# A change to a kernel

A Trainium2 kernel in raw Bass. Each change is traced through the code before it is run; then its result is given, and at the end why.

## The inputs

From the reference program:

~~~python
D_MODEL = 1024
BATCH = 1
SEQ = 1024
DEPTH = 1
MIX_WIDTH = D_MODEL
PLE_DIM = 256
DA_WIDTH = MIX_WIDTH // 2
DA_HEADS = 4
DA_V_DIM = DA_WIDTH // DA_HEADS
DA_HEAD_DIM = DA_V_DIM // 2
ROT_DIM = DA_HEAD_DIM // 4
ROPE_THETA = 500000.0
Q_BLOCK = 128
HG_WIDTH = MIX_WIDTH - DA_WIDTH
HG_HEADS = 4
HG_KEY_DIM = HG_WIDTH // HG_HEADS
HG_VAL_DIM = HG_WIDTH // HG_HEADS
CHUNK = 64
D_FF = 2816
CONV_WIDTH = 3
EPS = 1e-6
IN_SPLIT_SIZES = (
    DA_HEADS * 2 * DA_HEAD_DIM,
    DA_HEADS * 2 * DA_HEAD_DIM,
    DA_HEADS * DA_V_DIM,
    HG_HEADS * HG_KEY_DIM,
    HG_HEADS * HG_KEY_DIM,
    HG_HEADS * HG_KEY_DIM,
    HG_HEADS * HG_VAL_DIM,
    HG_HEADS * HG_VAL_DIM,
)
IN_COLS = sum(IN_SPLIT_SIZES)
IN_SPLIT_POINTS = tuple(int(c) for c in np.cumsum(IN_SPLIT_SIZES)[:-1])
HEAD_DIM = 64
CONV_HEADS = 4
ATTN_HEADS = 8
SGU_HEADS = 4
CONV_W = CONV_HEADS * HEAD_DIM
ATTN_W = ATTN_HEADS * HEAD_DIM
SGU_W = SGU_HEADS * HEAD_DIM
D_MIX = CONV_W + ATTN_W + SGU_W
def setup_inputs(seed=0):
    out = dict(first_inputs(seed))
    for name, value in second_inputs(seed + 1).items():
        if name != "x":
            out[name + "_2"] = value
    return out
def setup_inputs(seed=0):
    import zlib
    import numpy as np
    out = dict(_drawn_inputs(seed))
    spreads = {}
    factors = {'lam_q1': 64.0,
     'hg_lb_gamma': 3.104,
     'ffn_conv_b': 5.149,
     'norm_ple_g': 6.537,
     'q_norm_g_2': 5.144,
     'k_norm_g_2': 7.132,
     'sgu_norm_g_2': 6.376,
     'sgu_b_2': 4.696,
     'norm3_g_2': 36.358}
    for name, (base, spread) in spreads.items():
        noise = np.random.default_rng([zlib.crc32(name.encode()), seed]).standard_normal(out[name].shape)
        drawn = base * np.exp(spread * noise) if base else spread * noise
        out[name] = jnp.asarray(drawn.astype(out[name].dtype))
    for name, factor in factors.items():
        out[name] = (out[name] * factor).astype(out[name].dtype)
    return out
~~~

## The kernel

This version passes the check below. Parts that the changes do not touch are left out, as marked.

~~~python
import itertools
from contextlib import ExitStack
import numpy as np
import concourse.bass as bass
from concourse import mybir
F32 = mybir.dt.float32
F32R = mybir.dt.float32r
I32 = mybir.dt.int32
ALU = mybir.AluOpType
ACT = mybir.ActivationFunctionType
AX_X = mybir.AxisListType.X
P = 128
T = 1024
HALF = 512
KT = 8
FT = 22
FT2 = 32
PT = 2
# ... lines 19 to 22 left out
HEADS = 4
# ... lines 24 to 45 left out
U_DA = 0
U_HG = U_DA + 3 * HEADS
U_OUT = U_HG + 5 * HEADS
U_OUTH = U_OUT + KT
U_PLE = U_OUTH + KT
# ... lines 51 to 54 left out
U_SU = U_CV1 + 3
U_OUT2 = U_SU + 2
U_PLE2 = U_OUT2 + KT
# ... lines 58 to 71 left out
Q_MIX, Q_FFN, Q_PLE, Q_1, Q_2, Q_3 = range(0, 6 * KT, KT)
H_MIX, H_PLE, H_1, H_3 = range(0, 4 * KT, KT)
E_A22, E_S1, E_S3, E_A11, E_S2, E_A12, E_S4 = range(7)
B_OF = ("T4", "T1", "T3", "B11", "T2", "B21", "B22")
BANK = (0, 1, 2, 3, 4, 3, 4)
BANK_FIRST = (0, 4, 1, 6, 5, 6, 5)
PRE = 5
# ... lines 79 to 84 stand in the diff
        self.entry0, self.full0, self.pair0, self.group0 = entry0, full0, pair0, group0
        self.n_pairs = groups * pairs
        self.first_due, self.second_due = DUE[turn]
        self.full = 7 * self.n_pairs + 2 * KT * groups
        self.kinds = []
        for q in range(self.n_pairs):
# ... lines 91 to 100 left out
        self.before = [max([m for m in range(n) if self.slot[m] == self.slot[n]], default=None)
                       for n in range(self.entries)]
    def begins(self, q):
        return q % self.pairs == 0 and q > 0
    def place(self, e):
        return self.slot[e - self.entry0]
# ... lines 107 to 109 left out
    def entry(self, q, i):
        return self.entry0 + self.index["pair", q, i]
    def down_entry(self, g, c):
        return self.entry0 + self.index["down", g, c]
    def emb_entry(self, v, h):
        return self.entry0 + self.index["emb", v, h]
    def done(self, q, i):
        return self.full0 + 7 * q + i + 1 + 2 * KT * self.downs_before(q, i)
    def down_done(self, g, n):
        pairs = 7 * self.pairs * (g + 1) + (PRE if g + 1 < self.groups else 0)
        return self.full0 + pairs + 2 * KT * g + n + 1
# ... lines 121 to 124 left out
def first_loads(ff, q, g=None, c=None):
    before = 0 if ff is FF1 else FF1.n_pairs + 2 * FF1.groups
# ... lines 127 to 129 left out
    groups = 0 if q == 0 else (q - 1) // ff.pairs
    return before + q + 1 + 2 * groups
DUE = ((E_S3, E_A11), (E_A22, E_S1))
FF1 = Plan(0, G1, 2, 0, 0, 0, 0, (1, 3, 0, 2), (2, 3, 0, 1), 19)
FF2 = Plan(1, G2, 1, FF1.entries, FF1.full, FF1.n_pairs, G1, (0, 2, 1, 3), (0, 1, 2, 3), 13)
# ... lines 135 to 137 left out
def half_no(u, hf):
    return 2 * u + hf + 1
# ... lines 140 to 142 left out
def filling(u0, n, slots, nk=KT, first=0, end=None):
# ... lines 144 to 183 left out
def bass_two_blocks(nc, io):
    ctx = ExitStack()
    with ctx:
        def at(name, cols, off, dt=F32, parts=P):
            shape = [parts, *cols] if isinstance(cols, tuple) else [parts, cols]
            return nc.alloc_sbuf_tensor_at(name, shape, dt, offset=SBUF_BASE + off)
        def sem(name):
            return ctx.enter_context(nc.semaphore(name))
        KB = 1024
        a_hi = at("a_hi", (KT, T), 0, F32R)
# ... lines 194 to 198 left out
        w_raw = at("w_raw", (2, T), 160 * KB)
        w_hi = at("w_hi", (2, T), 168 * KB, F32R)
        w_lo = at("w_lo", (2, T), 176 * KB, F32R)
        rstd = at("rstd", T, 184 * KB)
        TMP = 188 * KB
        pad_a = at("pad_a", (2, 1032), TMP)
        sq = at("sq", (2, 1032), TMP)
        c_buf = at("c_buf", T, TMP + 8256)
        ss = at("ss", T, TMP + 8256 + 4096)
# ... lines 208 to 221 left out
        S0 = 64 * KB
        xpart = [at(f"part{k}", T, (16 + 4 * k if k < 4 else 32 + 4 * k) * KB) for k in range(KT)]
# ... lines 224 to 281 left out
        gv = at("gv", (2, T), S0 + 20 * KB)
        gu = at("gu", (2, T), TMP)
        gvt = at("gvt", (2, KT, P), S0 + 48 * KB)
# ... lines 285 to 293 stand in the diff
        fsq2 = at("fsq2", (2, T), S0 + 8 * KB)
        fss = at("fss", (2, T), S0 + 48 * KB)
        class Operands:
            def __init__(self, name, places, hidden):
                self.comb = [[at(f"{name}_comb{n}{j}", (4, HALF), pl[n] * KB, F32R) for n in range(2)]
                             for j, pl in enumerate(places)]
                self.stage = [at(f"{name}_stage{j}", (4, HALF), pl[1] * KB) for j, pl in enumerate(places)]
                self.lower = [[at(f"{name}_lower{n}{j}", T, pl[2 + n] * KB, F32R) for n in range(2)]
                              for j, pl in enumerate(places)]
                self.first = [[at(f"{name}_first{n}{j}", HALF, pl[4 + n] * KB, F32R) for n in range(2)]
                              for j, pl in enumerate(places)]
                self.hidden = [[at(f"{name}_hid{n}{t}", T, hidden[n][t] * KB, F32R) for t in range(NB)]
                               for n in range(2)]
            def block(self, name, j, low):
                if name == "B11":
                    return self.first[j][low][:, :]
                if name in ("B21", "B22"):
# ... lines 311 to 320 stand in the diff
        pad = at("pad", 1032, TMP)
        uv = at("uv", (2, HALF), TMP + 4128)
        uv_row = uv[:, :, :].rearrange("p a b -> p (a b)")
        conv = at("conv", T, TMP + 8256 + 4096)
        def ring(tile, r):
            return tile[:, r // 2, r % 2 * HALF:(r % 2 + 1) * HALF]
# ... lines 327 to 333 left out
        w_in = [sem(f"w_in{s}") for s in range(2)]
        w_hi_done = sem("w_hi_done")
        w_split = sem("w_split")
        acc_full = sem("acc_full")
        acc_free = sem("acc_free")
        x_in = [sem(f"x_in{k}") for k in range(KT)]
        x_out = sem("x_out")
        out_done = sem("out_done")
        h_hi = sem("h_hi")
        h_lo = sem("h_lo")
        sq_ready = sem("sq_ready")
        ss_ready = sem("ss_ready")
# ... lines 346 to 419 left out
        e_hi_done = sem("e_hi_done")
        e_lo = sem("e_lo")
        f_full = sem("f_full")
# ... lines 423 to 427 left out
        t_lo = sem("t_lo")
# ... lines 429 to 431 left out
        hid_ready = sem("hid_ready")
        hid_sq = sem("hid_sq")
        hid_hi = sem("hid_hi")
        hid_lo = sem("hid_lo")
        f_hi = sem("f_hi")
        f_lo = sem("f_lo")
        p_in = sem("p_in")
        p_hi = sem("p_hi")
        p_lo = sem("p_lo")
        pg_sig = sem("pg_sig")
        lam_ready = sem("lam_ready")
        g_ready = sem("g_ready")
        ho_mm = sem("ho_mm")
# ... lines 445 to 457 left out
        def _(sp_):
# ... lines 459 to 509 left out
            def weights(name, u0, n, cols=(T, T), first=0, skip=0):
                src = io[name]
                def load(i, s, u):
                    sp_.wait_ge(w_split, u - 1)
                    sp_.dma_start(w_raw[:, s, 0:cols[s]],
                                  src[bass.ds(2 * i + s + skip, 1), :, 0:cols[s]].rearrange("u p n -> (u p) n")
                                  ).then_inc(w_in[s], 16)
# ... lines 517 to 534 stand in the diff
                elif i == 0:
                    sp_.wait_ge(s_ready, 4 * (n - 1) + 3)
                elif i == 1:
                    sp_.wait_ge(s_ready, 4 * (n - 1) + 4)
                elif i == 2:
                    sp_.wait_ge(e_lo, ff.entry(q - 1, E_S3) + 1)
                else:
                    sp_.wait_ge(e_lo, ff.entry(q - 1, E_A22) + 1)
# ... lines 543 to 548 stand in the diff
                if c == 0 and ff.group0 + g:
                    sp_.wait_ge(e_lo, (ff.down_entry(g - 1, 2) if g else FF1.down_entry(G1 - 1, 2)) + 1)
                elif c == 1 and last and ff.begins(q):
                    sp_.wait_ge(e_lo, ff.down_entry(g - 1, 3) + 1)
                elif c == 1:
                    sp_.wait_ge(s_ready, 4 * (ff.pair0 + q) + 3)
                elif c >= 2:
                    sp_.wait_ge(e_lo, ff.down_entry(g, c - 2) + 1)
                src = io[name][g, :, c * HALF:(c + 1) * HALF]
                if c % 2:
                    sp_.dma_start(quarter[0], src).then_inc(quarter_in[0], 16)
                else:
                    sp_.dma_start(chunk[:, :], src).then_inc(chunk_in, 16)
            def load_emb(ff, name, v, h):
                if v:
                    sp_.wait_ge(e_lo, ff.emb_entry(0, h) + 1)
                elif h:
                    sp_.wait_ge(e_lo, ff.entry(ff.n_pairs - 1, E_A22) + 1)
                    sp_.wait_ge(s_ready, 4 * (ff.pair0 + ff.n_pairs - 1) + 1)
                else:
                    sp_.wait_ge(e_lo, ff.entry(ff.n_pairs - 1, E_S3) + 1)
# ... lines 570 to 579 stand in the diff
                    if ff.begins(q):
                        load_chunk(ff, second, g - 1, 0)
                    if q + 1 < ff.n_pairs:
                        load_quarter(ff, first, q + 1, 3)
                        load_quarter(ff, first, q + 1, 2)
# ... lines 585 to 598 stand in the diff
                    load_emb(ff, emb_name, 1, h)
                for u in range(u0, u0 + 2):
                    sp_.wait_ge(e_lo, (ff.emb_entry(1, 1) if u > u0 else ff.down_entry(ff.groups - 1, 3)) + 1)
                    sp_.dma_start(w_raw[:, u % 2, :], io[emb_name][NE + u - u0]).then_inc(w_in[u % 2], 16)
            feed_forward_weights(FF1, "w_gu", "w_dn", "p", "w_ple", U_PLE)
            weights("w_ple", U_PLE, KT, first=1, skip=NE)
# ... lines 605 to 610 left out
        def _(pool):
# ... lines 612 to 618 left out
            def split(u0, n, cols=(T, T)):
# ... lines 620 to 640 left out
                else:
                    with pool.Fori(0, n // 2, 1) as i:
                        for s in range(2):
                            one_unit(u0 + 2 * i + s, s, u0 // 2 + i, False)
            def sums_of_squares(q, k):
                pool.wait_ge(sq_ready, q + k + 1)
                if k:
                    pool.wait_ge(ss_ready, q + k)
# ... lines 649 to 675 stand in the diff
                        pool.wait_ge(quarter_in[i], 16 * (n + 2 * ff.turn + 1))
# ... lines 677 to 722 stand in the diff
            mm = nc.tensor.matmul
            def k_step(u, hf, k, s, hi, lo, nk, bank=None, free=None):
                bank = hf if bank is None else bank
                if k == 0 and hf == 0:
                    pe.wait_ge(w_split, u + 1)
                if k == 0 and free is not None:
                    pe.wait_ge(acc_free, free)
                elif k == 0 and bank == hf and not (isinstance(u, int) and half_no(u, hf) <= 2):
                    pe.wait_ge(acc_free, half_no(u, hf) - 2)
                cols = slice(hf * HALF, hf * HALF + HALF)
                wh, wl = w_hi[:, s, k * P:(k + 1) * P], w_lo[:, s, k * P:(k + 1) * P]
# ... lines 734 to 756 left out
            def gated_half(u, hf, k):
# ... lines 758 to 762 left out
                cols = slice(hf * HALF, hf * HALF + HALF)
                wh, wl = w_hi[:, u % 2, k * P:(k + 1) * P], w_lo[:, u % 2, k * P:(k + 1) * P]
# ... lines 765 to 798 left out
            def product_step(ff, of, q, i, j, bank, start, stop, done):
                r = ff.place(ff.entry(q, i))
                w = slice(j * P, (j + 1) * P)
                wh, wl = ring(w_hi, r)[:, w], ring(w_lo, r)[:, w]
                hi, lo = of.block(B_OF[i], j, 0), of.block(B_OF[i], j, 1)
                mm(ps[:, bank, :], wh, hi, start=start, stop=False, skip_group_check=True)
                mm(ps[:, bank, :], wh, lo, start=False, stop=False, skip_group_check=True)
                last = mm(ps[:, bank, :], wl, hi, start=False, stop=stop, skip_group_check=True)
                if done:
                    last.then_inc(f_full, 1)
# ... lines 809 to 823 left out
            def downward(ff, of, g):
                for c in range(4):
                    r = ff.place(ff.down_entry(g, c))
                    pe.wait_ge(e_lo, ff.down_entry(g, c) + 1)
                    for t in range(2):
                        for hf in range(2):
# ... lines 830 to 833 left out
                            cols = slice(hf * HALF, (hf + 1) * HALF)
                            for k in range(NB):
# ... lines 836 to 838 left out
                                wh, wl = ring(w_hi, r)[:, w], ring(w_lo, r)[:, w]
# ... lines 840 to 843 left out
                            last.then_inc(f_full, 1)
            def embed(ff, v):
                n = ff.pair0 + ff.n_pairs - 1
                for h in range(2):
                    r = ff.place(ff.emb_entry(v, h))
                    pe.wait_ge(e_lo, ff.emb_entry(v, h) + 1)
                    for t in range(2):
                        for hf in range(2):
# ... lines 852 to 854 left out
                            else:
                                pe.wait_ge(f_read, 7 * n + 5)
                            if e == KT:
# ... lines 858 to 883 stand in the diff
                product(ff, of, 0, 5)
                pe.wait_ge(acc_free, half_no(u_last, 1))
                st_bcast(n_stat, 1, 2)
                product(ff, of, 0, 6)
                for q in range(1, ff.n_pairs):
                    for i in range(7):
                        if i == PRE and ff.begins(q):
                            downward(ff, of, q // ff.pairs - 1)
                        product(ff, of, q, i)
                embed(ff, 0)
                downward(ff, of, ff.groups - 1)
                embed(ff, 1)
# ... lines 896 to 1257 left out
        def _(dve):
# ... lines 1259 to 1266 left out
            def col(name, j=0, n=1):
                return vec[:, bass.ds(VEC[name] + j, n)]
# ... lines 1269 to 1282 left out
            def prep(q, k, gain, xk, h):
                dve.wait_ge(h_hi, h + k + 1)
                stt(a_lo[:, k, :], xk, gain, a_hi[:, k, :].bitcast(F32), ALU.mult,
                    ALU.subtract).then_inc(h_lo, 1)
                dve.wait_ge(sq_ready, q + k + 1)
                if q + k:
                    dve.wait_ge(ss_ready, q + k)
                tt(ss[:, :], ss[:, :], sq[:, k % 2, 0:T], ALU.add).then_inc(ss_ready, 1)
# ... lines 1291 to 1396 left out
            def low(h, t, m):
                dve.wait_ge(qk_high, 4 * h + 2 * (1 - t) + m + 1)
                r, o = slice(64 * m, 64 * m + 64), slice(64 * (1 - m), 64 * (1 - m) + 64)
                hi = (dkk if t else dqs)[h % 2][m][r, :].bitcast(F32)
                ins = tt(dkl[h % 2][r, :] if t else dqs[h % 2][m][o, :], dq[h % 2][r, t, :], hi, ALU.subtract)
                if m:
                    ins.then_inc(qk_low, 1)
# ... lines 1404 to 1470 left out
            for h in range(HEADS):
# ... lines 1472 to 1482 left out
                def decay_pairs(l):
                    src, first = decays(l)
# ... lines 1485 to 1517 left out
                def decay(l, g):
                    hs, n = 1 << l, HALF >> (l + 1)
                    src, first = decays(l)
# ... lines 1521 to 1590 left out
            def staged(of, jj, gain):
# ... lines 1592 to 1599 left out
                stt(t4, b[:, 0:HALF], g4, t2, ALU.mult, ALU.subtract).then_inc(t_stage, 1)
            def lows(of, which, jj, gain):
                k, k4 = jj, jj + KPAIR
                t0 = 3 * (KPAIR * which + jj)
                dve.wait_ge(t_hi, t0 + 1)
                stt(of.first[jj][1][:, :], x[:, k, 0:HALF], col(gain, k), of.first[jj][0][:, :].bitcast(F32),
                    ALU.mult, ALU.subtract).then_inc(t_lo, 1)
                dve.wait_ge(t_hi, t0 + 2)
                stt(of.lower[jj][1][:, :], x[:, k4, :], col(gain, k4), of.lower[jj][0][:, :].bitcast(F32),
                    ALU.mult, ALU.subtract).then_inc(t_lo, 1)
# ... lines 1610 to 1615 stand in the diff
                    step(stt(x[:, k, :], x[:, k, :], col("final", k), rstd[:, :], ALU.mult, ALU.mult))
                nc.vector.memset(ss[:, :], 0.0).then_inc(ss_zero, 1)
                dve.wait_ge(xf_ready, 2)
# ... lines 1619 to 1626 stand in the diff
                    elif n in (1, 3):
                        staged(of, n // 2, gain)
                    elif n == 5:
                        dve.wait_ge(b_free, 1)
                        staged(of, 2, gain)
# ... lines 1632 to 1637 stand in the diff
                dve.wait_ge(f_full, ff.down_done(g, n))
                tt(x[:, u, c], ps[:, 5 + (2 * KT * (ff.group0 + g) + n) % 3, :], x[:, u, c],
                   ALU.add).then_inc(x_add, 1)
            def last_down(ff, h, gain):
                g = ff.groups - 1
                def low(k):
                    dve.wait_ge(h_hi, h + k + 1)
                    stt(a_lo[:, k, :], x[:, k, :], col(gain, k), a_hi[:, k, :].bitcast(F32), ALU.mult,
                        ALU.subtract).then_inc(h_lo, 1)
                dve.wait_ge(hid_lo, NB * (ff.group0 + g) + NB)
                nc.vector.memset(ss[:, :], 0.0).then_inc(ss_zero, 1)
# ... lines 1649 to 1672 left out
            def hidden_low(of, n, k, src):
                dve.wait_ge(hid_hi, n + 1)
                tt(of.hidden[1][k][:, :], src, of.hidden[0][k][:, :].bitcast(F32), ALU.subtract).then_inc(hid_lo, 1)
# ... lines 1676 to 1681 left out
            nc.vector.memset(ss[:, :], 0.0).then_inc(ss_zero, 1)
            for n in range(KT):
                k = KORD[n]
                dve.wait_ge(acc_free, half_no(U_OUT + n, 1))
                add_to_x(U_OUTH + n, k, xpart[n], 2 * (n % 2))
                dve.wait_ge(acc_free, half_no(U_OUTH + n, 1))
                if n % 2:
                    staged(of1, n // 2, "norm_ffn")
# ... lines 1690 to 1695 stand in the diff
            def gated_tile(q):
                n = 7 * q
                bk = BANK if q else BANK_FIRST
                gate = pad[:, 1:T + 1]
                some = adds(FF1, q)
# ... lines 1701 to 1791 left out
            def weights(p, n, hh):
                _, _, w, masked = SEGS[n]
                s = NSEG * p + n
                a = sa[:, 2 * (s % 2) + hh, 0:w]
                dve.wait_ge(sa_done, 2 * s + hh + 1)
                if masked:
                    step(tt(a[:, w - P:w], a[:, w - P:w], ctri[:, :], ALU.mult))
                dve.wait_ge(scanned, 2 * s + hh + 1)
                if s >= 2:
                    dve.wait_ge(sw_tr, 2 * (s - 2) + hh + 1)
                top = T if masked else T - SEGS[n - 1][2]
                tt(sw[:, 2 * (s % 2) + hh, 0:w], a, srem[:, hh, top - w + 1:top + 1],
                   ALU.mult).then_inc(sw_ready, 1)
# ... lines 1805 to 1906 left out
        def _(act):
            def av(out, in_, f, **kw):
                return nc.scalar.activation(out, in_, f, **kw)
# ... lines 1910 to 1917 left out
            def col(name, j=0, n=1):
                return vec[:, VEC[name] + j:VEC[name] + j + n]
            def dcol(name, j=0, n=1):
                return der[:, DER[name] + j:DER[name] + j + n]
            def prep(q, k, gain, xk):
                av(a_hi[:, k, :], xk, ACT.Copy, scale=gain).then_inc(h_hi, 1)
                if q + k >= 2:
                    act.wait_ge(ss_ready, q + k - 1)
                av(sq[:, k % 2, 0:T], xk, ACT.Square).then_inc(sq_ready, 1)
# ... lines 1927 to 2041 left out
            for h in range(HEADS):
# ... lines 2043 to 2077 left out
                act.wait_ge(acc_free, half_no(u + 4, 1))
                av(hg[:, :], hg[:, :], ACT.Silu).then_inc(silu_done, 1)
                act.wait_ge(ho_mm, h + 1)
                av(mix[:, HEADS + h, :], banks(6), ACT.Copy).then_inc(ho_out, 1)
                act.wait_ge(ho_out, h + 1)
                av(hkd_flat, mix[:, HEADS + h, :], ACT.Square).then_inc(o_sq, 1)
            st_sqrt(N_HG + HEADS - 1, 8)
            def rounded(first, last, m):
                act.wait_ge(mix_ready, m)
                for k in range(first, last):
                    av(b_hi[:, k, :], mix[:, k, :], ACT.Copy).then_inc(f_hi, 1)
            def load_x(source):
# ... lines 2090 to 2098 stand in the diff
                    act.wait_ge(ss_ready, q + n - 1)
                av(sq[:, n % 2, 0:T], x[:, KORD[n], :], ACT.Square).then_inc(sq_ready, 1)
            def highs(of, jj, gain):
                av(of.first[jj][0][:, :], x[:, jj, 0:HALF], ACT.Copy, scale=col(gain, jj)).then_inc(t_hi, 1)
                av(of.lower[jj][0][:, :], x[:, jj + KPAIR, :], ACT.Copy, scale=col(gain, jj + KPAIR)).then_inc(t_hi, 1)
            def output_weights_high(u, cols):
                act.wait_ge(w_split, u)
                act.wait_ge(w_in[u % 2], 16 * (u // 2 + 1))
                act.wait_ge(acc_full, half_no(u - 2, 1))
                av(w_hi[:, u % 2, 0:cols], w_raw[:, u % 2, 0:cols], ACT.Copy).then_inc(w_hi_done, 1)
# ... lines 2109 to 2118 stand in the diff
                av(emb[k][:, hf * HALF:(hf + 1) * HALF], ps[:, 2 * (e // KT) + e % 3, :], ACT.Copy).then_inc(e_out, 1)
            def entry_high(ff, e):
                if e >= ff.entry0 + ff.entries:
# ... lines 2122 to 2124 left out
                if before is not None:
                    held, a, b = ff.kinds[before]
                    if held == "pair":
                        act.wait_ge(f_full, ff.done(a, b))
                    elif held == "down":
                        act.wait_ge(f_full, ff.down_done(a, 4 * b + 3))
# ... lines 2131 to 2133 left out
                if kind == "emb":
                    act.wait_ge(quarter_in[2 + i], 16 * ff.emb_loads(q))
                    src = quarter[2 + i]
                elif kind == "down" and i % 2:
                    act.wait_ge(quarter_in[0], 16 * first_loads(ff, None, q, i))
                    src = quarter[0]
                elif kind == "down":
                    act.wait_ge(chunk_in, 16 * (2 * (ff.group0 + q) + i // 2 + 1))
                    src = chunk[:, :]
                elif i == E_A11:
                    act.wait_ge(quarter_in[0], 16 * first_loads(ff, q))
                    src = quarter[0]
                elif i == E_A12:
                    act.wait_ge(quarter_in[1], 16 * (n + 1))
                    src = quarter[1]
                elif i == E_A22:
                    act.wait_ge(quarter_in[3], 16 * (n + 2 * ff.turn + 1))
                    src = quarter[3]
                elif i == E_S3:
                    act.wait_ge(s_ready, 4 * n + 2)
                    src = quarter[2]
                else:
                    act.wait_ge(s_ready, 4 * n + {E_S1: 1, E_S2: 3, E_S4: 4}[i])
                    src = asum[:, :]
# ... lines 2158 to 2174 left out
            def squared_high(q, k):
                n = FF1.n_pairs + NB * q + k
                src = uv_row if k else pad[:, 0:T]
                act.wait_ge(hid_ready, n + 1)
                av(src, src, ACT.Square).then_inc(hid_sq, 1)
                act.wait_ge(hid_sq, NB * q + k + 1)
                av(of2.hidden[0][k][:, :], src, ACT.Copy).then_inc(hid_hi, 1)
            def feed_forward(ff, first_part, second_part, n_stat):
                for q in range(ff.n_pairs):
                    for i in range(7):
                        if i == PRE and ff.begins(q):
                            for c in range(4):
                                entry_high(ff, ff.down_entry(q // ff.pairs - 1, c) + 4)
                        if q and i == ff.first_due:
                            first_part(q - 1)
                        if q and i == ff.second_due:
# ... lines 2191 to 2198 stand in the diff
                        if q == 0 and i == E_A12:
                            keep_rstd(n_stat + 1, 2)
            def last_down(ff, q, gain, u0):
                e = ff.down_entry(ff.groups - 1, 0)
# ... lines 2203 to 2214 stand in the diff
                av(w_hi[:, 1, :], w_raw[:, 1, :], ACT.Copy).then_inc(w_hi_done, 1)
            output_weights_high(U_OUTH, HALF)
            mix_high(KT - 1, mg_hi[3][:, :])
            output_weights_high(U_OUTH + 1, HALF)
# ... lines 2219 to 2239 stand in the diff
            leave_embedding(0, 1)
            gelu(n_last)
            leave_embedding(0, 2)
            leave_embedding(0, 3)
            entry_high(FF1, FF1.down_entry(G1 - 1, 2))
# ... lines 2245 to 2383 left out
            entry_high(FF2, FF2.entry0 + 1)
            highs(of2, 2, "norm2")
            combined_high(of2, 1, 2)
            act.wait_ge(acc_full, half_no(U_OUT2 + KT - 1, 1))
            entry_high(FF2, FF2.entry0 + 2)
# ... lines 2389 to 2397 stand in the diff
            leave_embedding(1, 0)
            leave_embedding(1, 1)
            squared_high(n_last, 1)
            for n in range(2, KT):
                leave_embedding(1, n)
# ... lines 2403 to 2432 left out
def kernel(**inputs):
# ... lines 2434 to 2440 left out
    def cols(a, n):
# ... lines 2442 to 2449 left out
    vecs = {
# ... lines 2451 to 2454 left out
        "qn": cols(np.tile(v["q_norm_g_2"][0], 2), 1), "kn": cols(np.tile(v["k_norm_g_2"][0], 2), 1),
# ... lines 2456 to 2469 left out
    arrays["w_mix"] = tiles(v["w_in"][0], order)
    kord = list(KORD)
    arrays["w_out"] = np.concatenate([tiles(v["w_out"][0][:HALF], kord), tiles(v["w_out"][0][HALF:], kord)], 0)
# ... lines 2473 to 2494 left out
    io = {k: nc.dram_tensor(f"in_{k}", a.shape, mybir.dt.from_np(a.dtype), kind="ExternalInput").ap()
          for k, a in arrays.items()}
    io["out"] = nc.dram_tensor("out_x", (P, KT, T), F32, kind="ExternalOutput").ap()
# ... lines 2498 to 2501 left out
~~~

## The check

Each version is built for the chip and then run in the instruction-level simulator with its race detector on. The run must end, and the outputs must be finite and agree with the reference within bounds. A version can fail by a data race, a semaphore race, a deadlock, NaN or inf, wrong values, a read of memory that it has not written, or a refusal by the build. The simulator fills memory that was never written with NaN and refuses most reads of bytes that still belong to an earlier tile. The race detector takes semaphore waits and drains, with what follows from them, as order. Queue order serves between TensorE's matmuls and transposes, except in the row-tile case below; on another engine it does not order a compute instruction's write after an earlier compute instruction's read, whatever the distance. It also counts as data races, when nothing orders them, two engines on one PSUM bank and 32-partition quadrant, reads included; two matmuls from different row tiles of one tiling mode into one bank and quadrant; and two Pool instructions in which different Q7 cores both read or both write the same 16 partitions, the cores being counted from each operand's start partition. A wait on an engine's compute instruction covers its earlier compute instructions. Most reads of SBUF or PSUM bytes last written under another tensor's name are refused, padding included.

## Change 1, to the kernel above

~~~diff
--- before.py
+++ after.py
@@ -79,6 +79,7 @@
 COMB = {"T4": 0, "T1": 1, "T3": 2, "T2": 3}
 KORD = (0, 4, 1, 5, 2, 6, 3, 7)
 KPAIR = KT // 2
+SQ_POOL = (4, 6)
 class Plan:
     def __init__(self, turn, groups, pairs, entry0, full0, pair0, group0, order, late_order, switch):
         self.turn, self.groups, self.pairs = turn, groups, pairs
@@ -285,9 +286,9 @@
         gw = at("gw", (4, P), S0 + 32 * KB)
         gb = at("gb", (2, P), S0 + 34 * KB)
         gmask = at("gmask", P, S0 + 35 * KB)
-        p_raw = at("p_raw", (PT, T), S0 + 32 * KB)
+        p_raw = [at(f"p_raw{k}", T, S0 + o * KB) for k, o in enumerate((32, 56))]
         e_hi = at("e_hi", (PT, T), S0 + 40 * KB, F32R)
-        e_lo_ = at("e_lo_", (PT, T), S0 + 32 * KB, F32R)
+        e_lo_ = [at(f"e_lo_{k}", T, S0 + o * KB, F32R) for k, o in enumerate((32, 56))]
         emb = [at(f"emb{k}", T, S0 + 4 * k * KB) for k in range(KT)]
         fsq = at("fsq", (2, T), S0 + 40 * KB)
         rstd_f = at("rstd_f", T, S0 + 60 * KB)
@@ -311,10 +312,10 @@
                     c = HALF * (name == "B22")
                     return self.lower[j][low][:, c:c + HALF]
                 return self.comb[j][low][:, COMB[name], :]
-        of1 = Operands("fa", ((0, 8, 32, 36, 40, 42), (16, 24, 76, 44, 84, 86), (48, 104, 120, 92, 124, 126),
+        of1 = Operands("fa", ((0, 8, 32, 36, 40, 42), (120, 24, 76, 44, 84, 86), (48, 104, 16, 92, 20, 22),
                               (56, 96, 64, 68, 72, 74)), ((88, 80), (112, 116)))
-        of2 = Operands("fb", ((0, 8, 16, 20, 24, 26), (28, 36, 44, 48, 52, 54), (56, 64, 72, 76, 96, 98),
-                              (104, 120, 80, 84, 100, 102)), ((88, 92), (112, 116)))
+        of2 = Operands("fb", ((0, 8, 16, 20, 24, 26), (28, 36, 44, 48, 52, 54), (56, 96, 72, 76, 64, 66),
+                              (104, 120, 80, 84, 68, 70)), ((88, 92), (112, 116)))
         quarter = [w_raw[:, i // 2, i % 2 * HALF:(i % 2 + 1) * HALF] for i in range(4)]
         chunk = at("chunk", HALF, TMP + 8256 + 2048)
         asum = at("asum", HALF, TMP + 8256)
@@ -517,18 +518,11 @@
                 with sp_.Fori(first, n // 2, 1) as i:
                     for s in range(2):
                         load(i, s, u0 + 2 * i + s)
-            weights("w_mix", U_DA, U_OUT, first=(3 * HEADS + 4) // 2)
-            for k in range(2 * KT):
-                u = U_OUT + k
-                sp_.wait_ge(w_split, u - 1)
-                sp_.dma_start(w_raw[:, u % 2, 0:HALF], io["w_out"][k]).then_inc(w_in[u % 2], 16)
-                if k == 1:
-                    sp_.wait_ge(acc_full, half_no(U_OUT - 1, 1))
-                    for j in range(KT):
-                        sp_.dma_start(xpart[j][:, :], io["x"][:, KORD[j], :]).then_inc(x_in[j], 16)
             def load_quarter(ff, name, q, i):
                 n = ff.pair0 + q
-                if q == 0:
+                if q == 0 and i % 2 and ff.turn == 0:
+                    sp_.wait_ge(w_split, U_OUT)
+                elif q == 0:
                     sp_.wait_ge(w_split, (U_PLE, U_PLE2)[ff.turn] - 1 + i // 2)
                 elif i == 0 and ff.begins(q - 1):
                     sp_.wait_ge(e_lo, ff.down_entry((q - 1) // ff.pairs - 1, 3) + 1)
@@ -543,6 +537,17 @@
                     sp_.wait_ge(s_ready, 4 * (n - 1) + 1)
                 sp_.dma_start(quarter[i], io[name][2 * q + i // 2, :, i % 2 * HALF:(i % 2 + 1) * HALF]
                               ).then_inc(quarter_in[i], 16)
+            weights("w_mix", U_DA, U_OUT, first=(3 * HEADS + 4) // 2)
+            for k in range(2 * KT):
+                u = U_OUT + k
+                sp_.wait_ge(w_split, u - 1)
+                sp_.dma_start(w_raw[:, u % 2, 0:HALF], io["w_out"][k]).then_inc(w_in[u % 2], 16)
+                if k == 1:
+                    sp_.wait_ge(acc_full, half_no(U_OUT - 1, 1))
+                    for j in range(KT):
+                        sp_.dma_start(xpart[j][:, :], io["x"][:, KORD[j], :]).then_inc(x_in[j], 16)
+                    load_quarter(FF1, "w_gu", 0, 3)
+                    load_quarter(FF1, "w_gu", 0, 1)
             def load_chunk(ff, name, g, c):
                 last = g + 1 == ff.groups
                 q = ff.n_pairs - 1 if last else ff.pairs * (g + 1)
@@ -570,10 +575,10 @@
                 sp_.dma_start(quarter[2 + h], io[name][v, :, h * HALF:(h + 1) * HALF]
                               ).then_inc(quarter_in[2 + h], 16)
             def load_p(ff, name, k):
-                sp_.wait_ge(f_full, ff.done(ff.n_pairs - 1, 3 + k))
-                sp_.dma_start(p_raw[:, k, :], io[name][:, k, :]).then_inc(p_in, 16)
+                sp_.wait_ge(f_full, ff.done(ff.n_pairs - 1, E_S1))
+                sp_.dma_start(p_raw[k][:, :], io[name][:, k, :]).then_inc(p_in, 16)
             def feed_forward_weights(ff, first, second, p_name, emb_name, u0):
-                for i in range(4):
+                for i in (range(0, 4) if ff.turn else (0, 2)):
                     load_quarter(ff, first, 0, i)
                 for q in range(ff.n_pairs):
                     g = q // ff.pairs
@@ -585,14 +590,14 @@
                     else:
                         load_emb(ff, emb_name, 0, 1)
                         load_emb(ff, emb_name, 0, 0)
+                        load_p(ff, p_name, 0)
+                        load_p(ff, p_name, 1)
                     if ff.begins(q):
                         for c in range(1, 4):
                             load_chunk(ff, second, g - 1, c)
                     if q + 1 < ff.n_pairs:
                         load_quarter(ff, first, q + 1, 0)
                         load_quarter(ff, first, q + 1, 1)
-                load_p(ff, p_name, 0)
-                load_p(ff, p_name, 1)
                 for c in range(4):
                     load_chunk(ff, second, ff.groups - 1, c)
                 for h in range(2):
@@ -649,27 +654,33 @@
                 else:
                     pool.wait_ge(ss_zero, {Q_FFN: 1, Q_PLE: 2, Q_2: 3, Q_3: 4}[q])
                 nc.gpsimd.tensor_tensor(ss[:, :], ss[:, :], sq[:, k % 2, 0:T], ALU.add).then_inc(ss_ready, 1)
-            def lows_and_sums(u0, cols, q):
+            def lows_and_sums(ff, u0, cols, q):
                 for u in range(u0, u0 + KT):
                     s = u % 2
                     pool.wait_ge(w_hi_done, u + 1)
                     nc.gpsimd.tensor_tensor(w_lo[:, s, 0:cols], w_raw[:, s, 0:cols],
                                             w_hi[:, s, 0:cols].bitcast(F32), ALU.subtract).then_inc(w_split, 1)
-                    if u >= u0 + 2:
+                    if ff.turn == 0 and u == u0 + 4:
+                        low(ff, ff.entry(0, E_A22), quarter[3])
+                    if u0 + 2 <= u < u0 + 2 + SQ_POOL[ff.turn]:
                         sums_of_squares(q, u - u0 - 2)
-            def feed_forward(ff, q0, q1, u0):
+            def low(ff, e, src):
+                r = ff.place(e)
+                pool.wait_ge(e_hi_done, e + 1)
+                nc.gpsimd.tensor_tensor(ring(w_lo, r), src, ring(w_hi, r).bitcast(F32),
+                                        ALU.subtract).then_inc(e_lo, 1)
+            def feed_forward(ff, q1, u0):
                 tt = nc.gpsimd.tensor_tensor
-                def low(e, src):
-                    r = ff.place(e)
-                    pool.wait_ge(e_hi_done, e + 1)
-                    tt(ring(w_lo, r), src, ring(w_hi, r).bitcast(F32), ALU.subtract).then_inc(e_lo, 1)
                 def unit_low(u):
                     pool.wait_ge(w_hi_done, u + 1)
                     tt(w_lo[:, u % 2, :], w_raw[:, u % 2, :], w_hi[:, u % 2, :].bitcast(F32),
                        ALU.subtract).then_inc(w_split, 1)
+                def embedding_low(k):
+                    pool.wait_ge(p_hi, 2 * ff.turn + k + 1)
+                    tt(e_lo_[k][:, :], p_raw[k][:, :], e_hi[:, k, :].bitcast(F32), ALU.subtract).then_inc(p_lo, 1)
                 def chunk_lows(g):
                     for c in range(4):
-                        low(ff.down_entry(g, c), quarter[0] if c % 2 else chunk[:, :])
+                        low(ff, ff.down_entry(g, c), quarter[0] if c % 2 else chunk[:, :])
                 for q in range(ff.n_pairs):
                     n = ff.pair0 + q
                     for i in (3, 2):
@@ -677,46 +688,43 @@
                     if n:
                         pool.wait_ge(e_lo, (ff.entry(q - 1, E_S4) if q else FF1.entry(FF1.n_pairs - 1, E_S4)) + 1)
                     tt(asum[:, :], quarter[2], quarter[3], ALU.add).then_inc(s_ready, 1)
-                    low(ff.entry(q, E_A22), quarter[3])
+                    if q or ff.turn:
+                        low(ff, ff.entry(q, E_A22), quarter[3])
                     pool.wait_ge(quarter_in[0], 16 * first_loads(ff, q))
                     pool.wait_ge(s_ready, 4 * n + 1)
                     tt(quarter[2], quarter[0], quarter[2], ALU.subtract).then_inc(s_ready, 1)
-                    low(ff.entry(q, E_S1), asum[:, :])
-                    if q == 0:
-                        sums_of_squares(q0, KT - 2)
-                    low(ff.entry(q, E_S3), quarter[2])
-                    low(ff.entry(q, E_A11), quarter[0])
+                    low(ff, ff.entry(q, E_S1), asum[:, :])
+                    low(ff, ff.entry(q, E_S3), quarter[2])
+                    low(ff, ff.entry(q, E_A11), quarter[0])
                     pool.wait_ge(e_lo, ff.entry(q, E_S1) + 1)
                     tt(asum[:, :], asum[:, :], quarter[0], ALU.subtract).then_inc(s_ready, 1)
-                    if q == 0:
-                        sums_of_squares(q0, KT - 1)
-                    low(ff.entry(q, E_S2), asum[:, :])
+                    low(ff, ff.entry(q, E_S2), asum[:, :])
                     if ff.begins(q):
                         chunk_lows(q // ff.pairs - 1)
-                    low(ff.entry(q, E_A12), quarter[1])
+                    low(ff, ff.entry(q, E_A12), quarter[1])
+                    if q + 1 == ff.n_pairs:
+                        embedding_low(0)
                     pool.wait_ge(e_lo, ff.entry(q, E_S2) + 1)
                     tt(asum[:, :], quarter[1], asum[:, :], ALU.subtract).then_inc(s_ready, 1)
-                    low(ff.entry(q, E_S4), asum[:, :])
-                low(ff.emb_entry(0, 0), quarter[2])
-                low(ff.emb_entry(0, 1), quarter[3])
-                for k in range(PT):
-                    pool.wait_ge(p_hi, 2 * ff.turn + k + 1)
-                    tt(e_lo_[:, k, :], p_raw[:, k, :], e_hi[:, k, :].bitcast(F32), ALU.subtract).then_inc(p_lo, 1)
+                    low(ff, ff.entry(q, E_S4), asum[:, :])
+                low(ff, ff.emb_entry(0, 0), quarter[2])
+                embedding_low(1)
+                low(ff, ff.emb_entry(0, 1), quarter[3])
                 chunk_lows(ff.groups - 1)
                 for k in range(KT):
                     if k in (0, 2):
-                        low(ff.emb_entry(1, k // 2), quarter[2 + k // 2])
+                        low(ff, ff.emb_entry(1, k // 2), quarter[2 + k // 2])
                     if k == 6:
                         unit_low(u0)
                     sums_of_squares(q1, k)
                 unit_low(u0 + 1)
             split(U_DA, 6)
             split(U_OUT, KT, (HALF, HALF))
-            lows_and_sums(U_OUTH, HALF, Q_FFN)
-            feed_forward(FF1, Q_FFN, Q_PLE, U_PLE)
+            lows_and_sums(FF1, U_OUTH, HALF, Q_FFN)
+            feed_forward(FF1, Q_PLE, U_PLE)
             split(U_PLE + 2, U_OUT2 - U_PLE - 2)
-            lows_and_sums(U_OUT2, T, Q_2)
-            feed_forward(FF2, Q_2, Q_3, U_PLE2)
+            lows_and_sums(FF2, U_OUT2, T, Q_2)
+            feed_forward(FF2, Q_3, U_PLE2)
             split(U_PLE2 + 2, KT - 2)
         @block.tensor
         def _(pe):
@@ -858,26 +866,30 @@
                                 pe.wait_ge(f_read, 7 * n + 7)
                             c = slice(hf * HALF, (hf + 1) * HALF)
                             out = ps[:, 2 * v + e % 3, :]
+                            w = [slice((PT * t + k) * P, (PT * t + k + 1) * P) for k in range(PT)]
+                            for k in range(PT):
+                                if e == 0:
+                                    pe.wait_ge(p_hi, 2 * ff.turn + k + 1)
+                                mm(out, ring(w_lo, r)[:, w[k]], e_hi[:, k, c], start=(k == 0), stop=False)
+                                mm(out, ring(w_hi, r)[:, w[k]], e_hi[:, k, c], start=False, stop=False)
                             for k in range(PT):
                                 if e == 0:
                                     pe.wait_ge(p_lo, 2 * ff.turn + k + 1)
-                                w = slice((PT * t + k) * P, (PT * t + k + 1) * P)
-                                wh, wl = ring(w_hi, r)[:, w], ring(w_lo, r)[:, w]
-                                mm(out, wh, e_hi[:, k, c], start=(k == 0), stop=False)
-                                mm(out, wh, e_lo_[:, k, c], start=False, stop=False)
-                                last = mm(out, wl, e_hi[:, k, c], start=False, stop=(k == PT - 1))
+                                last = mm(out, ring(w_hi, r)[:, w[k]], e_lo_[k][:, c], start=False,
+                                          stop=(k == PT - 1))
                             last.then_inc(e_mm, 1)
             def feed_forward(ff, of, u_last, n_stat, ss_count):
                 t0 = 3 * KPAIR * ff.turn
-                for j in range(KPAIR):
-                    for i in range(4):
-                        if j == 0:
-                            pe.wait_ge(e_lo, ff.entry(0, i) + 1)
-                            if i in (0, 2):
-                                pe.wait_ge(acc_free, half_no(u_last - 1, i // 2))
+                for i in range(4):
+                    pe.wait_ge(e_lo, ff.entry(0, i) + 1)
+                    if i in (0, 2):
+                        pe.wait_ge(acc_free, half_no(u_last - 1, i // 2))
+                    for j in range(KPAIR - 1):
                         pe.wait_ge(t_lo, t0 + 3 * j + 3)
-                        product_step(ff, of, 0, i, j, BANK_FIRST[i], j == 0, j == KPAIR - 1 and i != 3,
-                                     j == KPAIR - 1)
+                        product_step(ff, of, 0, i, j, BANK_FIRST[i], j == 0, False, False)
+                pe.wait_ge(t_lo, t0 + 3 * KPAIR)
+                for i in range(4):
+                    product_step(ff, of, 0, i, KPAIR - 1, BANK_FIRST[i], False, i != 3, True)
                 product(ff, of, 0, 4)
                 pe.wait_ge(ss_ready, ss_count)
                 st_sums(ss, one, 1)
@@ -1610,6 +1622,11 @@
                 dve.wait_ge(t_hi, t0 + 3)
                 tt(of.comb[jj][1][:, :, :], of.stage[jj][:, :, :], of.comb[jj][0][:, :, :].bitcast(F32),
                    ALU.subtract).then_inc(t_lo, 1)
+            def late_sums(turn, q):
+                for n in range(SQ_POOL[turn], KT):
+                    dve.wait_ge(sq_ready, q + n + 1)
+                    dve.wait_ge(ss_ready, q + n)
+                    tt(ss[:, :], ss[:, :], sq[:, n % 2, 0:T], ALU.add).then_inc(ss_ready, 1)
             def out_projection(u0, turn, of, gain):
                 def scaled(k):
                     dve.wait_ge(x_in[k], 16 * turn)
@@ -1619,8 +1636,11 @@
                 scaled(KORD[0])
                 for n in range(KT):
                     add_to_x(u0 + n, KORD[n], bank=2 if n in (1, KT - 1) else 0)
-                    if n + 1 < KT:
+                    if n < 5:
                         scaled(KORD[n + 1])
+                    elif n == 5:
+                        scaled(KORD[6])
+                        scaled(KORD[7])
                     dve.wait_ge(acc_free, half_no(u0 + n, 1))
                     if n in (2, 4):
                         lows(of, 1, n // 2 - 1, gain)
@@ -1632,6 +1652,7 @@
                         lows(of, 1, 2, gain)
                 staged(of, 3, gain)
                 lows(of, 1, 3, gain)
+                late_sums(1, Q_2)
             def add_down(ff, g, n):
                 u, hf = n // 2, n % 2
                 c = slice(hf * HALF, (hf + 1) * HALF)
@@ -1690,6 +1711,7 @@
                 elif n:
                     lows(of1, 0, n // 2 - 1, "norm_ffn")
             lows(of1, 0, KPAIR - 1, "norm_ffn")
+            late_sums(0, Q_FFN)
             st_inverse(N_FFN, 8, 1.0 / T)
             for at_ in (0, T + 1):
                 step(nc.vector.memset(pad[:, at_:at_ + 1], 0.0))
@@ -2090,9 +2112,13 @@
                 for k in range(KT):
                     act.wait_ge(f_lo, F_MIX2 + k + 1)
                     act.dma_start(x[:, k, :], source[:, k, :]).then_inc(x_in[k], 16)
-            def prep_due(ff, q, gain, k):
+            def prep_due(ff, q, gain, k, between=None):
                 act.wait_ge(x_add, 2 * KT * (ff.group0 + ff.groups - 1) + 2 * k + 2)
-                prep(q, k, col(gain, k), x[:, k, :])
+                av(a_hi[:, k, :], x[:, k, :], ACT.Copy, scale=col(gain, k)).then_inc(h_hi, 1)
+                if between:
+                    between()
+                act.wait_ge(ss_ready, q + k - 1)
+                av(sq[:, k % 2, 0:T], x[:, k, :], ACT.Square).then_inc(sq_ready, 1)
             def square_of(q, n, u):
                 act.wait_ge(acc_free, half_no(u, 1))
                 if n >= 2:
@@ -2109,10 +2135,9 @@
             def combined_high(of, which, jj):
                 act.wait_ge(t_stage, KPAIR * which + jj + 1)
                 av(of.comb[jj][0][:, :, :], of.stage[jj][:, :, :], ACT.Copy).then_inc(t_hi, 1)
-            def round_embedding(turn):
-                for k in range(PT):
-                    act.wait_ge(p_in, 16 * (2 * turn + k + 1))
-                    av(e_hi[:, k, :], p_raw[:, k, :], ACT.Copy).then_inc(p_hi, 1)
+            def round_embedding(turn, k):
+                act.wait_ge(p_in, 16 * (2 * turn + k + 1))
+                av(e_hi[:, k, :], p_raw[k][:, :], ACT.Copy).then_inc(p_hi, 1)
             def leave_embedding(turn, e):
                 k, hf = e // 2, e % 2
                 act.wait_ge(e_mm, 2 * KT * turn + e + 1)
@@ -2191,8 +2216,8 @@
                             second_part(q - 1)
                         if i == (E_S2 if q else E_S1):
                             copy_first(ff, q)
-                        if q + 1 == ff.n_pairs and i == E_S4:
-                            round_embedding(ff.turn)
+                        if q + 1 == ff.n_pairs and i in (E_S2, E_A12):
+                            round_embedding(ff.turn, i - E_S2)
                         entry_high(ff, ff.entry(q, i) + 4)
                         if q == 0 and i == E_S2:
                             st_sqrt(n_stat, 8)
@@ -2203,12 +2228,12 @@
                 for k in range(KT):
                     if k in (1, 3):
                         entry_high(ff, e + 4 + k // 2)
-                    if k == KT - 1:
-                        act.wait_ge(w_in[0], 16 * (u0 // 2 + 1))
-                        act.wait_ge(f_full, ff.down_done(ff.groups - 1, 2 * KT - 1))
-                        av(w_hi[:, 0, :], w_raw[:, 0, :], ACT.Copy).then_inc(w_hi_done, 1)
-                    prep_due(ff, q, gain, k)
-                for n in range(KT, 2 * KT):
+                    prep_due(ff, q, gain, k, (lambda: leave_embedding(ff.turn, KT)) if k == KT - 1 else None)
+                leave_embedding(ff.turn, KT + 1)
+                act.wait_ge(w_in[0], 16 * (u0 // 2 + 1))
+                act.wait_ge(f_full, ff.down_done(ff.groups - 1, 2 * KT - 1))
+                av(w_hi[:, 0, :], w_raw[:, 0, :], ACT.Copy).then_inc(w_hi_done, 1)
+                for n in range(KT + 2, 2 * KT):
                     leave_embedding(ff.turn, n)
                 act.wait_ge(w_in[1], 16 * (u0 // 2 + 1))
                 act.wait_ge(e_mm, ff.emb_done(1, 1))
@@ -2219,21 +2244,20 @@
             for n in range(KT):
                 if n + 2 < KT:
                     output_weights_high(U_OUTH + n + 2, HALF)
-                if n % 2 == 0:
+                act.wait_ge(acc_free, half_no(U_OUTH + n, 1))
+                if n % 2:
+                    highs(of1, n // 2, "norm_ffn")
+                elif n:
+                    combined_high(of1, 0, n // 2 - 1)
+                if n < SQ_POOL[0]:
                     square_of(Q_FFN, n, U_OUTH + n)
-                    if n:
-                        combined_high(of1, 0, n // 2 - 1)
-                else:
-                    act.wait_ge(acc_free, half_no(U_OUTH + n, 1))
-                    highs(of1, n // 2, "norm_ffn")
-                    if n == KT - 1:
-                        entry_high(FF1, 2)
-                        entry_high(FF1, 3)
-                        combined_high(of1, 0, KPAIR - 1)
-                    square_of(Q_FFN, n, U_OUTH + n)
-                if n == KT - 2:
-                    entry_high(FF1, 0)
-                    entry_high(FF1, 1)
+                elif n in (4, 6):
+                    entry_high(FF1, n // 2 - 2)
+            entry_high(FF1, 2)
+            entry_high(FF1, 3)
+            combined_high(of1, 0, KPAIR - 1)
+            for n in range(SQ_POOL[0], KT):
+                square_of(Q_FFN, n, U_OUTH + n)
             feed_forward(FF1, gelu, gated_high, N_FFN)
             n_last = FF1.n_pairs - 1
             leave_embedding(0, 0)
@@ -2389,9 +2413,9 @@
             entry_high(FF2, FF2.entry0 + 3)
             act.wait_ge(acc_free, half_no(U_OUT2 + KT - 1, 1))
             highs(of2, 3, "norm2")
-            square_of(Q_2, KT - 2, U_OUT2 + KT - 2)
             combined_high(of2, 1, 3)
-            square_of(Q_2, KT - 1, U_OUT2 + KT - 1)
+            for n in range(SQ_POOL[1], KT):
+                square_of(Q_2, n, U_OUT2 + n)
             n_last = FF2.n_pairs - 1
             feed_forward(FF2, lambda q: squared_high(q, 0), lambda q: squared_high(q, 1), N_2)
             squared_high(n_last, 0)
~~~

### Trace

1. Hunks in order.
 - `SQ_POOL = (4, 6)`: how many sums of squares Pool keeps per turn.
 - `p_raw` and `e_lo_` become two tiles each, at 96 KB and 120 KB.
 - `of1` moves comb[1] hi to 120 and lower/first[2] to 16/20/22. `of2` moves comb[2] lo to 96 and first[2], first[3] to 64..72.
 - SP: quarters 3 and 1 of pair 0 are loaded at `k == 1`; `load_p` moves into the last pair.
 - Pool: `lows_and_sums` takes `ff`, adds `low(ff, ff.entry(0, E_A22), quarter[3])` at `u == u0 + 4` and trims its sums; `embedding_low` is spread out.
 - PE: `embed` and the first pair's products are reordered.
 - DVE: `late_sums` is added and `scaled` is regrouped.
 - ACT: `prep_due`, `round_embedding`, `last_down` and the U_OUTH loop are reordered.

2. Early quarters. Quarter 3 is `w_raw[:, 1, HALF:]` and quarter 1 is `w_raw[:, 0, HALF:]`. Output units load only `w_raw[:, u % 2, 0:HALF]`. Could unit 31 still be read from an upper half? U_OUT = 12 + 20 = 32, and `sp_.wait_ge(w_split, U_OUT)` means units 0..31 are split. Each quarter has its own semaphore, and the later loop for turn 0 loads only (0, 2), so nothing is loaded twice.

3. `p_raw` against operands. `load_p` waits `ff.done(ff.n_pairs - 1, E_S1)`. In `of1`, 96..100 is T4/T1 of comb[3] lo and 120..124 is T4/T1 of comb[1] hi, last read by products 0 and 1. In `of2` the same bytes are T4/T1 of comb[2] lo and comb[3] lo. `e_hi[:, 1]` at 108..112 covers T3/T2 of another comb. It is written at i = 5, after `entry_high(ff, ff.entry(q, i) + 4)` at i = 4. Its wait on the slot's former entry is `f_full` for product 4 if slots rotate by four; the slot lines are left out.

4. The two `load_p` DMAs share `p_in`, and ACT waits for 16 for the first. The Trainium skill's DMA page warns that two DMAs in flight on one semaphore can fill the count early. Before the change they were issued after products 3 and 4, with nothing ordering the first DMA's completion before the second's issue. The change makes the overlap closer but adds no new kind of increment. This stays an open risk, met only in the last pair of FF1.

5. `of1` at 16..24 holds xpart[0] and xpart[1]. `highs(of1, 2)` runs at n = 5 after `acc_free` for U_OUTH+5, past the adds of n = 0 and 1. DVE's `lows` write to first[2] lo at 22 follows its own `dve.wait_ge(acc_free, ...)`. `of2`'s stage[2] at 96 follows `dve.wait_ge(b_free, 1)`, whose increment is left out; undecided.

6. U_OUTH phase on ACT and Pool, with numbers. U_OUTH = 40. After Pool splits unit u, `w_split` is u + 1, as PE's `pe.wait_ge(w_split, u + 1)` confirms.
 Pool, for u = 40..47: wait `w_hi_done` u+1, write `w_lo`, increment `w_split`; at u = 44 run `low` of entry 0; for u = 42..45 run sum u-42.
 ACT, before the loop: highs of units 40 and 41. In iteration n: `output_weights_high(U_OUTH + n + 2, HALF)`, the `acc_free` wait, operand highs, then a square (n < 4) or `entry_high(FF1, n // 2 - 2)` (n = 4, 6).

7. First trips. n = 0: the high of unit 42 waits `w_split` >= 42, so unit 41 must be split; Pool does that freely. Square 0 is issued. Pool at 42 splits (43) and takes sum 0. n = 1: unit 43 waits 43, met; square 1. n = 2: unit 44 waits 44, met after Pool's unit 43; square 2 waits `ss_ready` 8 + 1 = 9, given by sum 0. n = 3: unit 45 waits `w_split` >= 45, met once Pool splits unit 44, which needs only the high of 44. Square 3 needs `ss_ready` 10, from sum 1 at u = 43, also met.

8. Middle trip, n = 4. Is entry 0 rounded before Pool needs it? Pool at u = 44 has made `w_split` 45, then runs `if ff.turn == 0 and u == u0 + 4: low(ff, ff.entry(0, E_A22), quarter[3])`. Its first instruction is `pool.wait_ge(e_hi_done, e + 1)`. FF1 has entry0 = 0 and E_A22 = 0, so it waits for 1. ACT's rounding of entry 0 is `elif n in (4, 6): entry_high(FF1, n // 2 - 2)`, at n = 4. Before it in the same iteration comes `output_weights_high(46, HALF)`, whose first line is `act.wait_ge(w_split, u)` with u = 46. That needs unit 45 split, and Pool reaches unit 45 only after the blocked `low`.

9. Can anything else release either wait? `w_split` 46 belongs to unit 45. A spare increment would let PE's `w_split` wait for unit 45 pass before its `w_lo` exists, contrary to the numbering used by SP, ACT and PE alike. For `e_hi_done`, the removed block rounded entry 0 only at n = 6, and the new loop holds the only printed replacement; an earlier hidden rounding would duplicate it. Both engines run their streams in order, and a wait holds back what follows. The cycle closes: Pool waits for ACT's entry 0, ACT waits for Pool's unit 45. Neither wait depends on timing.

10. Remaining places. `late_sums(0, Q_FFN)`: DVE sum 4 waits `ss_ready` 12 from Pool sum 3, and ACT's square 6 waits 13 from DVE sum 4, after `combined_high(of1, 0, KPAIR - 1)`; the chain would close. `last_down`: square 7 waits `ss_ready` q+6, given by Pool sums 0..5, before Pool's `unit_low(u0)`; no cycle there. `embed` starts only its first matmul with start, so each group accumulates properly. `leave_embedding(ff.turn, KT)` waits `e_mm`, which covers the last downward's reads of hidden tiles.

11. Ranking. The cycle of step 8 lies in the first block's output projection, ahead of the `p_in` question in FF1's last pair, and holds on every schedule. The forecast is that ACT stands at `w_split` >= 46, Pool at `e_hi_done` >= 1, and the version is rejected as a deadlock.

Verdict before the run: it deadlocks (chance of passing: 3 in 100).

### Result

The version deadlocked.

~~~text
DeadlockException: Deadlock detected!
simulate(): machine quiescent with 7 timeline(s) still parked — deadlock:
  Core 0: PL waits for ACT, ACT waits for PL.
  The program has branches, so an instruction said to be still to come may never run.
  Core 0: PL is stuck at I-1328 (TensorTensor, kernel.py:670): e_hi_done (Sem199) is 0 and must be >= 1. ACT I-23213 (Activation, kernel.py:1931) would add 1, but comes 4 instructions after I-23207, where ACT is stuck; 381 more instructions would add to it.
  Core 0: ACT is stuck at I-23207 (EventSemaphore, just before kernel.py:1931): w_split (Sem105) is 45 and must be >= 46. PL I-1333 (TensorTensor, kernel.py:661) would add 1, but comes 3 instructions after I-1328, where PL is stuck; 18 more instructions would add to it.
  Core 0: PE is stuck at I-6676 (EventSemaphore, just before kernel.py:773): w_split (Sem105) is 45 and must be >= 46. PL I-1333 (TensorTensor, kernel.py:661) would add 1, but comes 3 instructions after I-1328, where PL is stuck; 18 more instructions would add to it.
  Core 0: DVE is stuck at I-19057 (TensorTensor, kernel.py:1623): t_hi (Sem206) is 5 and must be >= 6. ACT I-23211 (Activation, kernel.py:1931) would add 1, but comes 3 instructions after I-23207, where ACT is stuck; 18 more instructions would add to it.
  Core 0: SP is stuck at I-415 (DMACopy, kernel.py:544): w_split (Sem105) is 45 and must be >= 46. PL I-1333 (TensorTensor, kernel.py:661) would add 1, but comes 3 instructions after I-1328, where PL is stuck; 18 more instructions would add to it.
~~~

## Trying a fix

Step 8 found it: Pool's low at line 670 waits `e_hi_done` >= 1, ACT `w_split` >= 46; PE, DVE and SP follow. Same slip in FF1's last pair: `embedding_low(0)` waits for `p_hi` ahead of the fourth `s_ready`, which ACT's E_S4 rounding needs before `round_embedding`.

~~~diff
--- before.py
+++ after.py
@@ -661,5 +661,5 @@
                     nc.gpsimd.tensor_tensor(w_lo[:, s, 0:cols], w_raw[:, s, 0:cols],
                                             w_hi[:, s, 0:cols].bitcast(F32), ALU.subtract).then_inc(w_split, 1)
-                    if ff.turn == 0 and u == u0 + 4:
+                    if ff.turn == 0 and u == u0 + 5:
                         low(ff, ff.entry(0, E_A22), quarter[3])
                     if u0 + 2 <= u < u0 + 2 + SQ_POOL[ff.turn]:
@@ -703,9 +703,8 @@
                         chunk_lows(q // ff.pairs - 1)
                     low(ff, ff.entry(q, E_A12), quarter[1])
-                    if q + 1 == ff.n_pairs:
-                        embedding_low(0)
                     pool.wait_ge(e_lo, ff.entry(q, E_S2) + 1)
                     tt(asum[:, :], quarter[1], asum[:, :], ALU.subtract).then_inc(s_ready, 1)
                     low(ff, ff.entry(q, E_S4), asum[:, :])
+                embedding_low(0)
                 low(ff, ff.emb_entry(0, 0), quarter[2])
                 embedding_low(1)
~~~

Pool now splits unit 45 and raises `w_split` to 46 before the low of entry 0, so ACT can reach its rounding at n = 4. `embedding_low(0)` after the E_S4 low lets ACT round E_S4 and then the embedding. Every count is unchanged. What remains is the new placement of the operand tiles, the shared `p_in` and waits in left-out lines, none of which the stopped run reached. Chance of passing: 73 in 100.

The patched version failed with a semaphore race.

~~~text
SemaphoreRace: Activation (I-23975) waits for semaphore $217 p_in >= 16, which can be met by SP (I-694) (incremented it to 16) and also by SP (I-696) (incremented it to 32): on hardware the wait may pass after either.
~~~

### A second try, on top of the first

The deadlock is gone from the message; another fault that it hid now shows, the open risk of step 4. ACT's wait for `p_in` >= 16 is `round_embedding(0, 0)`. SP's I-694 and I-696, the two `load_p` DMAs, each add 16 and reach 16 and 32. Both wait only for `ff.done(ff.n_pairs - 1, E_S1)`, and the change issues them back to back, so the second is ordered neither after ACT's wait nor after the first one's completion. Its engines' increments may fill the 16 before `p_raw[0]` has landed. A repair can order the second DMA after the first's full count. A wait on `p_in` in `load_p` for k = 1 does so at the source: 16 in FF1 and 48 in FF2.

~~~diff
--- before.py
+++ after.py
@@ -577,4 +577,6 @@
             def load_p(ff, name, k):
                 sp_.wait_ge(f_full, ff.done(ff.n_pairs - 1, E_S1))
+                if k:
+                    sp_.wait_ge(p_in, 16 * (2 * ff.turn + k))
                 sp_.dma_start(p_raw[k][:, :], io[name][:, k, :]).then_inc(p_in, 16)
             def feed_forward_weights(ff, first, second, p_name, emb_name, u0):
~~~

The second load starts only when `p_in` holds 16 in FF1 or 48 in FF2, so its increment follows those that ACT's wait counts. The first DMA is already issued and needs nothing further, so SP cannot close a cycle, and no total changes. The risk left is elsewhere: data races in the moved operand tiles, or left-out waits around `embed` and `leave_embedding`, which the race report may still hide. Chance of passing: 77 in 100.

The patched version passed the check.

The run confirms that no deadlock, race or wrong value is left on the check's inputs; it was not run on a chip. Both faults are cured by real order. The price is that the two `load_p` DMAs no longer overlap, that SP's later loads stand behind the first one's completion, that the low of entry 0 comes one unit later, and that `embedding_low(0)` comes after the E_S4 low. No run tested that last move alone, so its cycle is not proven by one.

## Why change 1 failed

Two rules decide the case. The first comes from the code and the message: an engine's stream stops at an unmet wait, so an increment that another engine needs first must not stand behind that wait. Before the change Pool took entry 0 only in `feed_forward`, after all the units of `lows_and_sums`, so its wait held back no `w_split` of the output projection. The Trainium skill's page on debugging hangs lists unsatisfiable semaphore waits as a cause of kernel hangs, so a chip would hang too (not run).

The second rule concerns `p_in`. An increment that a `>=` wait does not count is safe if it is ordered after the wait or after the counted increments, and races if it is after neither and can fill the count in place of a counted one. The Trainium skill's DMA page gives the reason: a DMA's engines finish independently, so two DMAs in flight can fill one count together. Before the change the two loads waited for different products, 3 and 4; the printed lines do not settle why that passed.

The trace in hindsight. The forecast of a deadlock was right. Step 8 decided it, and step 9 closed the other sources.

Step 4 puts the risk in the last pair of FF1, where the race was reported; `load_p` serves both plans, and ACT's wait `16 * (2 * turn + k + 1)` counts both turns. Its "adds no new kind of increment" made too little of the new place and waits. The kernel before the change passed, while with the first cycle removed the run was rejected for this very sharing. The patched version keeps the one semaphore and makes the second load wait for the first.

Step 10 goes through the remaining places and passes over `embedding_low(0)`, which the change put ahead of the fourth `s_ready` of the last pair. By the printed order ACT rounds E_S4 before it calls `round_embedding` there in FF1. The first try moved that call, so no run shows that cycle by itself.

Step 3's slot rotation and step 5's `b_free` rested on left-out lines. The patched version passes with those tiles where the change put them, which shows no fault there but does not print the waits.

To carry over. When one engine's low-part step is moved up between unit splits, list what the engine that feeds it must wait for before its matching increment, and check that none of those counts lies behind the moved step. When two DMAs share a semaphore and a wait counts only the first, check that the second is ordered after the first one's full count or after that wait.
